# A change to a kernel

A Trainium2 kernel in raw Bass. Each change is traced through the code before it is run; then its result is given, and at the end why.

## The inputs

From the reference program:

~~~python
D_MODEL = 1024
BATCH = 1
SEQ = 512
DEPTH = 1
RET_HEADS = 4
RET_DK = 256
RET_DV = 512
RET_QK = RET_HEADS * RET_DK
RET_V = RET_HEADS * RET_DV
RET_CHUNK = 128
ROPE_BASE = 10000.0
LRU_WIDTH = 1536
LRU_BLOCKS = 8
LRU_BLOCK = LRU_WIDTH // LRU_BLOCKS
CONV_WIDTH = 4
LRU_C = 8.0
N_GROUPS = 4
EXPERTS_PER_GROUP = 8
N_EXPERTS = N_GROUPS * EXPERTS_PER_GROUP
TOP_K = 2
D_EXPERT = 512
MOE_ROWS = 128
IN_WIDTHS = (RET_QK, RET_QK, RET_V, RET_V, LRU_WIDTH, LRU_WIDTH, 2 * D_MODEL)
LN_EPS = 1e-5
DEEPNORM_ALPHA = (2.0 * DEPTH) ** 0.25
DEEPNORM_BETA = (8.0 * DEPTH) ** -0.25
kernel_name = 'hybrid_retention_rglru_hmoe_deepnorm'
~~~

The reference program's inputs, by name, type and shape:

~~~text
x: float32 [1, 512, 1024]
w_in: float32 [1, 1024, 11264]
b_merge: float32 [1, 2048]
conv_w: float32 [1, 4, 1536]
conv_b: float32 [1, 1536]
w_rg_r: float32 [1, 8, 192, 192]
b_rg_r: float32 [1, 1536]
w_rg_i: float32 [1, 8, 192, 192]
b_rg_i: float32 [1, 1536]
lru_lambda: float32 [1, 1536]
w_ret_o: float32 [1, 2048, 1024]
w_lru_o: float32 [1, 1536, 1024]
w_out: float32 [1, 1024, 1024]
ln1_g: float32 [1, 1024]
ln1_b: float32 [1, 1024]
w_group: float32 [1, 1024, 4]
b_group: float32 [1, 4]
w_exp_router: float32 [1, 1024, 32]
b_exp_router: float32 [1, 32]
w_e_gate: float32 [1, 32, 1024, 512]
w_e_up: float32 [1, 32, 1024, 512]
w_e_down: float32 [1, 32, 512, 1024]
ln2_g: float32 [1, 1024]
ln2_b: float32 [1, 1024]
~~~

## The kernel

This version passes the check below. Parts that the changes do not touch are left out, as marked.

~~~python
from contextlib import ExitStack
import numpy as np
import concourse.bass as bass
from concourse import mybir
F32 = mybir.dt.float32
F32R = mybir.dt.float32r
BF16 = mybir.dt.bfloat16
I32 = mybir.dt.int32
ALU = mybir.AluOpType
ACT = mybir.ActivationFunctionType
AX = mybir.AxisListType.X
ds = bass.ds
P = 128
TOKENS, D = 512, 1024
TT = TOKENS // P
KD = D // P
HEADS, DK, DV = 4, 256, 512
WIDTH, BLOCK = 1536, 192
WT = WIDTH // P
GROUPS, PER_GROUP, EXPERTS, FE = 4, 8, 32, 512
OFF_Q, OFF_K, OFF_V = 0, HEADS * DK, 2 * HEADS * DK
OFF_G = OFF_V + HEADS * DV
OFF_U = OFF_G + HEADS * DV
# ... lines 24 to 27 left out
ROWS = 64
BLOCKS = TOKENS // ROWS
MAX_OVERFLOW = (2 * TOKENS) // ROWS - 1
# ... lines 31 to 36 stand in the diff
U_GREC = U_LRU + 24
U_LO = U_GREC + 8
U_QK0 = U_LO + 16
# ... lines 40 to 43 left out
U_OUT = U_RET3 + 4
U_END = U_OUT + 8
MRING = 21
M_END = 6 * EXPERTS
LAST = EXPERTS - 1
def gu_unit(e):
    return 6 * e - 2 if e else 0
def down_unit(e):
    return 6 * e + (8 if e < LAST else 4)
class Unit:
    def __init__(self, base, j=0, i=0, per=0, ring=RING):
        assert per % ring == 0
        self.at = (base, i, per, ring)
# ... lines 57 to 60 left out
    def ahead(self, d):
        base, i, per, ring = self.at
# ... lines 63 to 65 left out
        self.eng, self.sem, self.done, self.more = eng, sem, 0, 0
# ... lines 67 to 69 left out
    def wait(self):
        self.eng.wait_ge(self.sem, self.done + self.more)
# ... lines 72 to 76 left out
def layer(nc, io, out):
    ctx = ExitStack()
    with ctx:
        BASE = 16896
        ctx.enter_context(nc.sbuf_tensor("fence", [P, 53000], F32))
        def at(name, kb, shape, dt=F32):
            return nc.alloc_sbuf_tensor_at(name, shape, dt, offset=BASE + int(kb * 1024))
        def sem(name):
            return ctx.enter_context(nc.semaphore(name))
        bank = ctx.enter_context(nc.psum_tensor("bank", [P, 8, 512], F32))
# ... lines 87 to 100 left out
        inv = at("inv", 193, [P, TOKENS])
# ... lines 102 to 109 left out
        decay = at("decay", 180, [P, HEADS, TOKENS])
# ... lines 111 to 113 left out
        mrg_hi, mrg_lo = at("mrg_hi", 160, [P, KD, TOKENS], F32R), at("mrg_lo", 176, [P, KD, TOKENS], F32R)
        wo_hi = at("wo_hi", 0, [P, 2, KD, D // 2], F32R)
        wo_lo = [at("wo_lo0", 144, [P, KD, D // 2], F32R), at("wo_lo1", 128, [P, KD, D // 2], F32R)]
# ... lines 117 to 123 stand in the diff
        pick = at("pick", 132, [P, TOKENS], F32R)
        y_hi, y_lo = at("y_hi", 134, [P, D // 2], F32R), at("y_lo", 140, [P, D // 2], F32R)
        xg = at("xg", 136, [P, D])
        silu = at("silu", 200, [P, FE // P, ROWS])
        ht, ht_last = at("ht", 201, [P, FE // P, ROWS]), at("ht_last", 202, [P, FE // P, ROWS])
        iota_t = at("iota_t", 142, [P, TOKENS])
        pick_last = at("pick_last", 130, [P, TOKENS], F32R)
        y_hi_last, y_lo_last = at("y_hi_last", 136, [P, D // 2], F32R), at("y_lo_last", 138, [P, D // 2], F32R)
        lists_w = at("lists_w", 203, [P, LIST_COLS], I32)
        bank_x = bank[:, 4, :].rearrange("p (k n) -> p k n", n=ROWS)
        bank_t = bank[:, 5, :].rearrange("p (k n) -> p k n", n=P)
        ln2 = at("ln2", 40, [P, 2, D])
        c = [204.25]
        def small(name, cols, dt=F32, size=4):
            t = at(name, c[0], [P, cols], dt)
            c[0] += (cols * size + 31) // 32 * 32 / 1024
            return t
        ident = small("ident", P)
# ... lines 142 to 147 left out
        stats, mv = small("stats", 12 * TT), small("mv", 2)
        scale_v = small("scale_v", 3)
# ... lines 150 to 157 left out
        def rt(name, shape, dt=F32, size=4):
# ... lines 159 to 167 left out
        ln_rows, rstd = rt("ln_rows", P), rt("rstd", TT)
# ... lines 169 to 181 left out
        list_w_dram = nc.dram_tensor("list_w_dram", [ROWS * LIST_COLS, 1], I32).ap()
        loaded = [sem(f"weights_loaded{k}") for k in range(RING)]
        hi_done, split_done, units_done = sem("hi_done"), sem("split_done"), sem("units_done")
        vec_in, x_in, vec_turned, vec_ready = sem("vec_in"), [sem(f"x_in{t}") for t in range(TT)], sem("vec_turned"), sem("vec_ready")
        ident_ok, xt_turned, xt_hi_ok, xt_split = sem("ident_ok"), sem("xt_turned"), sem("xt_hi_ok"), sem("xt_split")
        lam_e, rate_ok, pads_ok = sem("lam_e"), sem("rate_ok"), sem("pads_ok")
        rg_in, rg_hi_ok, rg_split, rg_done = sem("rg_in"), sem("rg_hi_ok"), sem("rg_split"), sem("rg_done")
        cur_ok, u_out, conv_ok, conv_hi_ok, conv_split = sem("cur_ok"), sem("u_out"), sem("conv_ok"), sem("conv_hi_ok"), sem("conv_split")
        gelu_ok, gates_ok, tanh_ok, decay_ok, sqrt_ok, tail_ok, lru_split = sem("gelu_ok"), sem("gates_ok"), sem("tanh_ok"), sem("decay_ok"), sem("sqrt_ok"), sem("tail_ok"), sem("lru_split")
        grec_ok, lo_ok = sem("grec_ok"), sem("lo_ok")
        tables_in = sem("tables_in")
        roped, qk_hi_ok, qk_split = sem("roped"), sem("qk_hi_ok"), sem("qk_split")
        v_hi_ok, v_split = sem("v_hi_ok"), sem("v_split")
        scored, masked_ok, p_hi_ok, p_split, pv_ok = sem("scored"), sem("masked_ok"), sem("p_hi_ok"), sem("p_split"), sem("pv_ok")
        silu_ok, var_ok, std_ok, rstd_ok, normed_ok = sem("silu_ok"), sem("var_ok"), sem("std_ok"), sem("rstd_ok"), sem("normed_ok")
# ... lines 197 to 205 stand in the diff
        list_set, scattered, lists_in, idx_ok, ovf_ready, x2a_ok = (sem(n) for n in ("list_set", "scattered", "lists_in", "idx_ok", "ovf_ready", "x2a_ok"))
        hot_r_ok, ids_ok, ids_w_ok, first_built, weights_built, first_idx = (sem(n) for n in ("hot_r_ok", "ids_ok", "ids_w_ok", "first_built", "weights_built", "first_idx"))
        first_ready = sem("first_ready")
        m_loaded = [sem(f"m_loaded{k}") for k in range(MRING)]
        m_done = sem("m_done")
        xg_in, xe_turned, xe_ok = sem("xg_in"), sem("xe_turned"), sem("xe_ok")
        gu_out, gu_turned, m_silu, ht_ok = sem("gu_out"), sem("gu_turned"), sem("m_silu"), sem("ht_ok")
        pick_ok, yhi_ok, ylo_ok, z_made, z_added = sem("pick_ok"), sem("yhi_ok"), sem("ylo_ok"), sem("z_made"), sem("z_added")
        ovf_in, cur_w_ok, marks = sem("ovf_in"), sem("cur_w_ok"), sem("marks")
        pe_marks, x_idx_set = sem("pe_marks"), sem("x_idx_set")
        ln2_in = sem("ln2_in")
        f_var, f_std, f_ok, stored = (sem(n) for n in ("f_var", "f_std", "f_ok", "stored"))
        w_in = io["w_in"][0].rearrange("(k p) n -> p k n", p=P)
# ... lines 219 to 227 stand in the diff
            return v.rearrange("a n -> (a n)").partition_broadcast(P)
        block = ctx.enter_context(nc.Block())
        @block.sync
        def _(sp):
            def load(u, dst_cols, src, k):
                sp.wait_ge(split_done, u.n + 1)
                dst = raw[:, u.slot, 0:dst_cols].rearrange("p (k n) -> p k n", k=k)
                sp.dma_start(dst, src).then_inc(loaded[u.slot], 16)
# ... lines 236 to 239 left out
            for name, r, n in vectors:
                src = io[name][0]
                src = src.rearrange("k (t p) -> (k t) p", p=P) if name == "conv_w" else src.rearrange("(t p) -> t p", p=P)
                sp.dma_start(vec_rows[r:r + n, :], src).then_inc(vec_in, 16)
# ... lines 244 to 277 left out
            def load_ret(h, u):
                for j in range(4):
                    rows = w_ret[:, ds(4 * h, 4), 256 * j:256 * j + 256] if not isinstance(h, int) else w_ret[:, 4 * h:4 * h + 4, 256 * j:256 * j + 256]
                    load(u.ahead(j), 1024, rows, 4)
            sp.wait_ge(lru_split, WT + 3)
            sp.wait_ge(conv_split, WT)
            sp.dma_start(rope[:, :, :], io["rope"].rearrange("a p n -> p a n")).then_inc(tables_in, 16)
# ... lines 285 to 292 stand in the diff
                sp.dma_start(ln_rows[r:r + KD, :], io[name][0].rearrange("(k p) -> k p", p=P)).then_inc(router_in, 16)
            load_qk(0, Unit(U_QK0))
            with sp.Fori(0, HEADS - 1) as h:
# ... lines 296 to 298 left out
            load_vg(HEADS - 1, Unit(U_LAST))
            for k in range(KD):
                load_cols(Unit(U_GRET, k), OFF_MERGE + P * k)
            load_ret(HEADS - 1, Unit(U_RET3))
            for k in range(KD):
                u = Unit(U_OUT, k)
                sp.wait_ge(split_done, u.n + 1)
                sp.dma_start(raw[:, u.slot, :], w_out[k]).then_inc(loaded[u.slot], 16)
# ... lines 307 to 313 stand in the diff
                if n == 9:
                    sp.wait_ge(proj_ok, TT)
                if n == 13:
                    sp.wait_ge(proj_ok, 2 * TT)
                if n == 19:
                    sp.wait_ge(x2_ok, TT)
                if n == 20:
# ... lines 321 to 343 stand in the diff
            with sp.If(n_over > 0):
                sp.wait_ge(scattered, 16 * 16)
                for half in (0, ROWS):
                    sp.dma_start(lists[half:half + ROWS, :], list_dram.rearrange("(p n) a -> p (n a)", p=ROWS)).then_inc(lists_in, 16)
                    sp.dma_start(lists_w[half:half + ROWS, :], list_w_dram.rearrange("(p n) a -> p (n a)", p=ROWS)).then_inc(lists_in, 16)
                with sp.Fori(0, MAX_OVERFLOW) as j:
                    with sp.If(n_over > j):
                        e = sp.value_load(ovf_row[0:1, ds(j + 16, 1)], min_val=0, max_val=EXPERTS - 1)
# ... lines 352 to 362 stand in the diff
            sp.wait_ge(stored, 16 * TT)
        @block.gpsimd
        def _(pool):
            steps = Steps(pool, pool_steps)
            pool.memset(ident[:, :], 0.0).then_inc(ident_ok, 1)
            pool.wait_ge(ident_ok, 1)
            pool.affine_select(out=ident[:, :], in_=ident[:, :], compare_op=ALU.not_equal, fill=1.0, base=0,
# ... lines 370 to 373 left out
            pool.dma_start(list_dram.rearrange("(p n) a -> p (n a)", p=P), lists[:, 0:ROWS * LIST_COLS // P]).then_inc(list_empty, 16)
            pool.dma_start(list_w_dram.rearrange("(p n) a -> p (n a)", p=P), lists[:, 0:ROWS * LIST_COLS // P]).then_inc(list_empty, 16)
            pool.wait_ge(ret_out, 8 * HEADS)
            for k in range(KD):
# ... lines 378 to 380 left out
                pool.tensor_tensor(acc[:, k, :], acc[:, k, :], merge[:, k, :], ALU.add).then_inc(acc_ok, 1)
# ... lines 382 to 425 left out
        def _(act):
            def copy(dst, src):
                return act.activation(dst, src, ACT.Copy)
# ... lines 429 to 566 left out
            for k in range(KD):
# ... lines 568 to 570 left out
                act.wait_ge(p_split, 4 * HEADS)
# ... lines 572 to 574 left out
            def split_out_hi(n):
# ... lines 576 to 580 left out
                copy(wo_hi[:, :, n - U_OUT, :], raw[:, u.slot, :].rearrange("p (b n) -> p b n", b=2)).then_inc(hi_done, 1)
            nxt = U_RET3 + 3
            for j in range(4):
# ... lines 584 to 586 left out
                for k in (2 * j, 2 * j + 1):
                    act.wait_ge(merged, k + 1)
                    act.wait_ge(ret_split, 4 * HEADS + 4)
# ... lines 590 to 595 stand in the diff
            def zt_out(n):
                act.wait_ge(z_turned, n + 1)
                if n >= 4:
# ... lines 599 to 617 stand in the diff
            act.wait_ge(x2_stored, 16 * TT)
            for t in range(TT):
                act.activation(x2[:, t, :], x2[:, t, :], ACT.Copy, scale=ALPHA).then_inc(x2a_ok, 1)
            def xe_out(s):
                act.wait_ge(xe_turned, s + 1)
                copy(xe[:, :, :], bank_x[:, :, :]).then_inc(xe_ok, 1)
            def finished(n):
# ... lines 625 to 637 stand in the diff
            act.wait_ge(ovf_ready, 1)
            silu_part(0)
            act.wait_ge(first_ready, 1)
            for e in range(LAST - 1):
                gu_evict(gu_unit(e + 1))
                xe_out(e + 2)
                y_high(down_unit(e), 1, y_hi, first_w[:, e:e + 1])
                silu_part(e + 1)
            gu_evict(gu_unit(LAST))
            silu_part(LAST)
# ... lines 648 to 653 stand in the diff
                with act.Fori(0, MAX_OVERFLOW) as j:
                    with act.If(n_over > j):
                        xe_out(j + EXPERTS)
                        gu_evict(6 * j + M_END)
                        silu_part(j + EXPERTS)
                        act.wait_ge(cur_w_ok, 2 * j + 2)
                        y_high(6 * j + (M_END + 4), 1, y_hi, cur_w[:, 0:1])
            for t in range(TT):
                act.wait_ge(f_var, t + 1)
                act.activation(scale_v[:, 0:1], mv[:, 1:2], ACT.Sqrt).then_inc(f_std, 1)
        @block.vector
        def _(dve):
            step = Steps(dve, dve_steps)
            def tt(dst, a, b, op):
# ... lines 668 to 907 left out
            def split_out_lo(n):
# ... lines 909 to 912 left out
                else:
                    for half in range(2):
                        last = sub(wo_lo[half][:, n - U_OUT, :], raw[:, u.slot, 512 * half:512 * half + 512], wo_hi[:, half, n - U_OUT, :])
                    last.then_inc(split_done, 1)
            nxt = U_RET3 + 3
            dve.wait_ge(gret_ok, KD)
            for j in range(4):
# ... lines 920 to 927 left out
                for k in pair:
                    dve.wait_ge(ret_out, 8 * HEADS + k + 1)
                    tt(acc[:, k, :], acc[:, k, :], g_ret[:, k, :], ALU.add).then_inc(merged, 1)
                for k in pair:
# ... lines 932 to 953 stand in the diff
                step(dve.memset(ones[:, :], 1.0))
                dve.wait_ge(ln_turned, 1)
# ... lines 956 to 958 left out
                step(dve.tensor_reduce(w_sum[:, 36:72], wb3.rearrange("p k n -> p n k"), AX, ALU.add))
                step.wait()
                dve.tensor_reduce(w_sum[:, 0:36], w3.rearrange("p k n -> p n k"), AX, ALU.add).then_inc(w_summed, 1)
            def fold_totals():
                dve.wait_ge(w_totals, 1)
                step(tt(b_rt[:, :], b_rt[:, :], bank[:, 7, 100:136], ALU.add))
                dve.scalar_tensor_tensor(w3, bank[:, 7, 64:100].unsqueeze(1).to_broadcast([P, KD, 36]), -1.0 / D, w3,
# ... lines 966 to 979 stand in the diff
                    if n == 2 * TT:
                        logits(0)
                        logits(1)
                    dve.wait_ge(proj_ok, n)
                    z = x2[:, t, 512 * half:512 * half + 512]
                    dve.scalar_tensor_tensor(z, z, ALPHA, bank[:, t, :], ALU.mult, ALU.add).then_inc(z_ok, 1)
                    dve.wait_ge(z_ok, n)
# ... lines 987 to 1000 stand in the diff
                v3 = vals
                h3 = hot.rearrange("p (t n) -> p t n", t=TT)
                step(dve.tensor_reduce(best, v3, AX, ALU.max))
                step.wait()
                step(tt(h3, v3, wide(best, n), ALU.is_ge))
# ... lines 1006 to 1011 left out
                step(tt(h3, it, wide(red[:, :], n), ALU.is_equal))
# ... lines 1013 to 1078 left out
            dve.scalar_tensor_tensor(addr[:, :], af[:, 8:16], -float(EXPERTS), si, ALU.add, ALU.add).then_inc(addr_ok, 1)
# ... lines 1080 to 1094 left out
            dve.tensor_reduce(ovf_col[:, :], over_s[:, :], AX, ALU.add).then_inc(ovf_ok, 1)
# ... lines 1096 to 1099 left out
            def build_pick(dst, t_col):
                dve.tensor_scalar(dst[:, :], iota_t[:, :], t_col, None, ALU.is_equal).then_inc(pick_ok, 1)
            def h_part(s, dst):
                dve.wait_ge(m_silu, s + 1)
# ... lines 1104 to 1110 stand in the diff
                    if not first:
                        dve.wait_ge(z_added, a + (t - 3))
                    z = x2[:, t, :].rearrange("p (b n) -> p b n", b=2)
                    tt(z, z, bank[:, 2:4, :] if t % 2 == 0 else bank[:, 6:8, :], ALU.add).then_inc(z_added, 1)
# ... lines 1115 to 1132 left out
            with dve.If(n_over > 0):
                dve.wait_ge(lists_in, 64)
                with dve.Fori(0, MAX_OVERFLOW) as j:
                    with dve.If(n_over > j):
                        col = dve.value_load(ovf_row[0:1, ds(j, 1)], min_val=0, max_val=LIST_COLS - 1)
                        dve.tensor_copy(cur_t[:, :], lists[:, ds(col, 1)]).then_inc(cur_w_ok, 1)
                        dve.tensor_copy(cur_w[:, :], lists_w[:, ds(col, 1)].bitcast(F32)).then_inc(cur_w_ok, 1)
                        dve.wait_ge(cur_w_ok, 2 * j + 2)
                        build_pick(pick, cur_t[:, 0:1])
# ... lines 1142 to 1153 stand in the diff
                n = len(pairs)
                for x, (sh, sl, mh, ml) in enumerate(pairs):
                    pe.matmul(dst, sh, mh, start=first and x == 0, stop=False)
                    pe.matmul(dst, sh, ml, start=False, stop=False)
                    ins = pe.matmul(dst, sl, mh, start=False, stop=last and x == n - 1)
# ... lines 1159 to 1161 left out
            def cols_unit(u, b, splitting=False):
                ready(u)
                for k in range(KD):
                    if splitting:
                        pe.wait_ge(xt_split, k + 1)
                    last = products(bank[:, b, :], [(w_hi[:, u.slot, P * k:P * k + P], w_lo[:, u.slot, P * k:P * k + P],
                                                     xt_hi[:, k, :], xt_lo[:, k, :])], k == 0, k == KD - 1)
                last.then_inc(units_done, 1)
# ... lines 1170 to 1180 left out
            for k in range(KD):
                for t in range(TT):
# ... lines 1183 to 1186 left out
                    last = pe.transpose(bank[:, k, P * t:P * t + P], x_rows[:, t, P * k:P * k + P], ident[:, :])
# ... lines 1188 to 1239 left out
            def turn(h):
                pe.wait_ge(normed_ok, 4 * h + 8)
                for j in range(4):
                    pe.wait_ge(silu_ok, 4 * h + j + 1)
                    for t in range(TT):
                        last = pe.transpose(bank[:, 4 + j, P * t:P * t + P], normed[:, t, P * j:P * j + P], ident[:, :])
                    last.then_inc(turned, 1)
            def pe_vg(h, u):
                for m in range(4):
                    ready(u.ahead(m))
                    slot = u.ahead(m).slot
                    for t in range(TT):
                        if m == 0:
                            pe.wait_ge(ret_out, 8 * h + 4 + t + 1)
                        last = products(bank[:, 4 + t, :], [
# ... lines 1255 to 1271 left out
            def pe_ret(h, u):
                pe.wait_ge(ret_split, 4 * h + 8)
                for j in range(4):
                    ready(u.ahead(j))
                    slot = u.ahead(j).slot
                    for k in (2 * j, 2 * j + 1):
                        if k >= 4:
                            pe.wait_ge(ret_out, 8 * h + k - 3 + 8)
                        last = products(bank[:, 4 + k % 4, :], [
# ... lines 1281 to 1283 left out
                    last.then_inc(units_done, 1)
            pe_qk(0, Unit(U_QK0))
            with pe.Fori(0, HEADS - 1) as h:
# ... lines 1287 to 1289 left out
            pe_vg(HEADS - 1, Unit(U_LAST))
            for k in range(KD):
                if k == 4:
                    turn(HEADS - 1)
                pe.wait_ge(normed_ok, 4 * HEADS + 4 if k >= 3 else 4 * HEADS + k + 1)
                if k >= 4:
                    pe.wait_ge(gret_ok, k - 3)
# ... lines 1297 to 1316 stand in the diff
                last.then_inc(routed, 1)
            def project(half, t, ks):
                for k in ks:
                    if half == 0 and t == 0:
                        pe.wait_ge(split_done, U_OUT + k + 1 + RING)
                        pe.wait_ge(mrg_split, k + 1)
                    last = products(bank[:, t, :], [
                        (mrg_hi[:, k, P * t:P * t + P], mrg_lo[:, k, P * t:P * t + P],
                         wo_hi[:, half, k, :], wo_lo[half][:, k, :])], k == 0, k == KD - 1)
                if ks[-1] == KD - 1:
                    last.then_inc(proj_ok, 1)
            pe.wait_ge(gret_ok, KD)
            for t in (0, 1):
                project(0, t, range(6))
            for t in (0, 1):
                project(0, t, range(6, KD))
# ... lines 1333 to 1358 stand in the diff
            keep_warm(16)
            pe.wait_ge(members_ok, 1)
            for t in range(TT + 1):
                dst = bank[:, 7, 32 * t:32 * t + 32]
                for k in range(min(t + 1, TT)):
                    last = pe.matmul(dst, tri_bf[:, :] if k == t else ones_bf[:, :], mem_bf[:, 32 * k:32 * k + 32],
                                     start=k == 0, stop=k == min(t, TT - 1))
            last.then_inc(ranked, 1)
            keep_warm(3)
            pe.wait_ge(z_ok, 2 * TT)
            pe.wait_ge(ids_ok, 1)
            pe.wait_ge(hot_r_ok, 1)
            for j in range(2 * TT):
                for side in (0, ROWS):
                    last = pe.matmul(bank[side:side + ROWS, 3, 0:EXPERTS], hot_r[:, j, :], ids[:, j, :], start=j == 0, stop=j == 2 * TT - 1)
            last.then_inc(first_built, 1)
            pe.wait_ge(ids_w_ok, 1)
            for j in range(2 * TT):
                for side in (0, ROWS):
                    last = pe.matmul(bank[side:side + ROWS, 6, 256:256 + EXPERTS], hot_r[:, j, :], ids_w[:, j, :], start=j == 0, stop=j == 2 * TT - 1)
            last.then_inc(weights_built, 1)
            def turn_x(s):
                pe.wait_ge(xg_in, 16 * s + 16)
# ... lines 1382 to 1390 stand in the diff
            def gate_up_half(half, gate, up):
                for k in range(4):
                    for side, w in ((0, gate), (ROWS, up)):
                        last = pe.matmul(bank[side:side + ROWS, 0, :], xe[:, 4 * half + k, :], w[:, FE * k:FE * k + FE],
                                         start=half == 0 and k == 0, stop=half == 1 and k == 3)
                        if k == 3:
                            last.then_inc(m_done, 1)
            def gate_up(e, half):
                if half == 0:
                    pe.wait_ge(xe_ok, e + 1)
                    if e:
                        pe.wait_ge(gu_out, e)
                n = gu_unit(e) + 2 * half
# ... lines 1404 to 1406 left out
            def turn_gu(s):
                pe.wait_ge(gu_out, s + 1)
                if not (isinstance(s, int) and s == 0):
                    pe.wait_ge(ht_ok, s)
                for k in range(FE // P):
                    last = pe.transpose(bank_t[:, k, :], gu_sb[:, P * k:P * k + P], ident[:, :])
                last.then_inc(gu_turned, 1)
            def down_half(half, h, b, w):
                for k in range(2):
                    for c_ in range(2):
                        last = pe.matmul(bank[ROWS * c_:ROWS * c_ + ROWS, b, :], h[:, 2 * half + k, :],
# ... lines 1418 to 1428 left out
            def combine(a, tiles, sources, first=False):
                for t in tiles:
                    if not (first and t < 2):
                        pe.wait_ge(z_added, a + (t - 1))
                    for x, (choose, high, low) in enumerate(sources):
                        for y in (high, low):
                            for b in range(2):
                                side = ROWS * b
                                last = pe.matmul(bank[:, (2 if t % 2 == 0 else 6) + b, :], choose[side:side + ROWS, P * t:P * t + P],
# ... lines 1438 to 1493 left out
_INS = ['x', 'w_in', 'b_merge', 'conv_w', 'conv_b', 'w_rg_r', 'b_rg_r', 'w_rg_i', 'b_rg_i', 'lru_lambda', 'w_ret_o',
# ... lines 1495 to 1497 left out
    half = DK // 2
    inv = np.float32(10000.0) ** (-np.arange(half, dtype=np.float32) / np.float32(half))
# ... lines 1500 to 1509 left out
    arrays, io = {}, {}
    rope, decay = _tables()
    given = {n: inputs[n] for n in _INS}
    given.update(rope=rope, decay=decay)
# ... lines 1514 to 1516 left out
        io[name] = nc.dram_tensor(f"in_{name}_dram", a.shape, mybir.dt.from_np(a.dtype), kind="ExternalInput").ap()
# ... lines 1518 to 1521 left out
~~~

## The check

Each version is built for the chip and then run in the instruction-level simulator with its race detector on. The run must end, and the outputs must be finite and agree with the reference within bounds. A version can fail by a data race, a semaphore race, a deadlock, NaN or inf, wrong values, a read of memory that it has not written, or a refusal by the build. The simulator fills memory that was never written with NaN and refuses most reads of bytes that still belong to an earlier tile.

## Change 1, to the kernel above

~~~diff
--- before.py
+++ after.py
@@ -31,6 +31,12 @@
 LIST_COLS = BLOCKS * EXPERTS
 OVER = (BLOCKS - 1) * EXPERTS
 NO_ROW = 4096
+TURNS = (0, 1, 2, 4, 3, 5, 6, 7)
+NEAR = 4
+def by_rows(ap):
+    return ap.rearrange("q (p b) -> q b p", b=NEAR)
+def stored_rows(ap):
+    return ap.rearrange("q (b p) -> q b p", b=NEAR)
 V_CONV_W, V_CONV_B, V_BR, V_BI, V_LAM, V_MERGE, V_ROWS = 0, 48, 60, 72, 84, 96, 112
 RING = 4
 U_LRU = 0
@@ -117,7 +123,8 @@
         ln1 = at("ln1", 32, [P, 2, D])
         x2 = at("x2", 64, [P, TT, D])
         z_t = at("z_t", 192, [P, 4, D // 2])
-        w_b, ones, w_sum = at("w_b", 198, [P, KD * 36]), at("ones", 199.125, [P, P]), at("w_sum", 199.625, [P, 72])
+        w_b, ones, w_sum = at("w_b", 192, [P, KD * 36]), at("ones", 193.125, [P, P]), at("w_sum", 193.625, [P, 72])
+        ln1_b_in, ln2_g_in = at("ln1_b_in", 196, [P, D]), at("ln2_g_in", 48, [P, D])
         m_raw = [at(f"m_raw{n}", kb, [P, 2048]) for n, kb in enumerate((80, 88, 96, 104, 112, 120, 40, 48, 56, 0, 8, 144, 152, 160, 168, 176, 184, 16, 24, 32, 192))]
         xe = at("xe", 128, [P, KD, ROWS])
         gu_sb = at("gu_sb", 130, [P, FE])
@@ -197,9 +204,11 @@
         turned, retf_ok, ret_hi_ok, ret_split, ret_out = sem("turned"), sem("retf_ok"), sem("ret_hi_ok"), sem("ret_split"), sem("ret_out")
         gret_ok, acc_ok, merged, mrg_hi_ok, mrg_split = sem("gret_ok"), sem("acc_ok"), sem("merged"), sem("mrg_hi_ok"), sem("mrg_split")
         ln1_in, res_in = sem("ln1_in"), sem("res_in")
+        ln1_ordered, ln2_ordered = sem("ln1_ordered"), sem("ln2_ordered")
         proj_ok, z_ok, x2_var, x2_std, x2_ok = (sem(n) for n in ("proj_ok", "z_ok", "x2_var", "x2_std", "x2_ok"))
         z_turned, zt_ok, routed, x2_stored = sem("z_turned"), sem("zt_ok"), sem("routed"), sem("x2_stored")
         ln_turned, w_summed, w_totals, w_folded = sem("ln_turned"), sem("w_summed"), sem("w_totals"), sem("w_folded")
+        halves_read, logits_ok = sem("halves_read"), sem("logits_ok")
         router_in, consts_ok = sem("router_in"), sem("consts_ok")
         dve_steps, pool_steps = sem("dve_steps"), sem("pool_steps")
         list_empty, exp_ok, members_ok, ranked, ovf_ok, ovf_turned, addr_ok = (sem(n) for n in ("list_empty", "exp_ok", "members_ok", "ranked", "ovf_ok", "ovf_turned", "addr_ok"))
@@ -219,9 +228,9 @@
         w_lru = io["w_lru_o"][0].rearrange("(k p) n -> p k n", p=P)
         w_ret = io["w_ret_o"][0].rearrange("(k p) n -> p k n", p=P)
         w_out = io["w_out"][0].rearrange("(k p) n -> k p n", p=P)
-        w_gate = io["w_e_gate"][0].rearrange("e (a p b) n -> p e a (b n)", p=P, b=2)
-        w_up = io["w_e_up"][0].rearrange("e (a p b) n -> p e a (b n)", p=P, b=2)
-        w_down = io["w_e_down"][0].rearrange("e (k p) n -> p e k n", p=P)
+        w_gate = io["w_e_gate"][0].rearrange("e (a p b) n -> p e a (b n)", p=P, b=NEAR)
+        w_up = io["w_e_up"][0].rearrange("e (a p b) n -> p e a (b n)", p=P, b=NEAR)
+        w_down = io["w_e_down"][0].rearrange("e (h p b) n -> p e h (b n)", p=P, b=2)
         x_view = io["x"][0].rearrange("(t p) d -> t p d", p=P)
         out_view = out[0].rearrange("(t p) d -> t p d", p=P)
         def row(v):
@@ -285,8 +294,10 @@
             sp.dma_start(decay[:, :, :], io["decay"].rearrange("h p n -> p h n")).then_inc(tables_in, 16)
             sp.wait_ge(rg_done, 24 + 6)
             w_rt_v = w_rt[:, :].rearrange("p (k n) -> p k n", k=KD)
-            sp.dma_start(w_rt_v[:, :, 0:GROUPS], io["w_group"][0].rearrange("(k p) n -> p k n", p=P)).then_inc(router_in, 16)
-            sp.dma_start(w_rt_v[:, :, GROUPS:36], io["w_exp_router"][0].rearrange("(k p) n -> p k n", p=P)).then_inc(router_in, 16)
+            for a in range(KD // NEAR):
+                ks, rows_a = slice(NEAR * a, NEAR * a + NEAR), slice(P * NEAR * a, P * NEAR * (a + 1))
+                sp.dma_start(w_rt_v[:, ks, 0:GROUPS], io["w_group"][0][rows_a].rearrange("(p b) n -> p b n", b=NEAR)).then_inc(router_in, 16)
+                sp.dma_start(w_rt_v[:, ks, GROUPS:36], io["w_exp_router"][0][rows_a].rearrange("(p b) n -> p b n", b=NEAR)).then_inc(router_in, 16)
             sp.dma_start(b_rt[:, 0:GROUPS], row(io["b_group"])).then_inc(router_in, 16)
             sp.dma_start(b_rt[:, GROUPS:36], row(io["b_exp_router"])).then_inc(router_in, 16)
             for r, name in ((0, "ln1_g"), (KD, "ln1_b")):
@@ -307,7 +318,8 @@
             sp.wait_ge(split_done, U_END + RING)
             sp.wait_ge(units_done, U_OUT + RING)
             sp.dma_start(ln1[:, 0, :], row(io["ln1_g"])).then_inc(ln1_in, 16)
-            sp.dma_start(ln1[:, 1, :], row(io["ln1_b"])).then_inc(ln1_in, 16)
+            sp.wait_ge(qk_split, 4 * HEADS)
+            sp.dma_start(ln1_b_in[:, :], row(io["ln1_b"])).then_inc(ln1_in, 16)
             sp.dma_start(x2[:, :, :], io["x"][0].rearrange("(t p) d -> p t d", p=P)).then_inc(res_in, 16)
             sp.wait_ge(mrg_split, KD)
             def load_m(n, src):
@@ -321,23 +333,23 @@
                     sp.wait_ge(routed, 2 * TT)
                 if n >= MRING:
                     sp.wait_ge(m_done, n + 1 - MRING)
-                sp.dma_start(m_raw[n % MRING][:, :].rearrange("p (k n) -> p k n", k=2), src).then_inc(m_loaded[n % MRING], 16)
+                sp.dma_start(m_raw[n % MRING][:, :].rearrange("p (k n) -> p k n", k=src.shape[1]), src).then_inc(m_loaded[n % MRING], 16)
             def expert(w, e, k0, k1):
                 return w[:, ds(e, 1), k0:k1, :].rearrange("p e k n -> p (e k) n")
             def load_gate_up(e):
                 for half in range(2):
-                    load_m(gu_unit(e) + 2 * half, expert(w_gate, e, 2 * half, 2 * half + 2))
-                    load_m(gu_unit(e) + 2 * half + 1, expert(w_up, e, 2 * half, 2 * half + 2))
+                    load_m(gu_unit(e) + 2 * half, expert(w_gate, e, half, half + 1))
+                    load_m(gu_unit(e) + 2 * half + 1, expert(w_up, e, half, half + 1))
             def load_down(e):
                 for half in range(2):
-                    load_m(down_unit(e) + half, expert(w_down, e, 2 * half, 2 * half + 2))
+                    load_m(down_unit(e) + half, expert(w_down, e, half, half + 1))
             load_gate_up(0)
             for e in range(LAST):
                 load_gate_up(e + 1)
                 load_down(e)
             load_down(LAST)
-            sp.wait_ge(m_done, M_END - MRING + 4)
-            sp.dma_start(ln2[:, 0, :], row(io["ln2_g"])).then_inc(ln2_in, 16)
+            sp.wait_ge(m_done, M_END - MRING + 5)
+            sp.dma_start(ln2_g_in[:, :], row(io["ln2_g"])).then_inc(ln2_in, 16)
             sp.dma_start(ln2[:, 1, :], row(io["ln2_b"])).then_inc(ln2_in, 16)
             sp.wait_ge(ovf_ready, 1)
             n_over = sp.value_load(ovf_row[0:1, 32:33], min_val=0, max_val=MAX_OVERFLOW)
@@ -352,11 +364,11 @@
                         sp.wait_ge(m_done, 6 * j + M_END)
                         for half in range(2):
                             for x, w in enumerate((w_gate, w_up)):
-                                sp.dma_start(m_raw[2 * half + x][:, :].rearrange("p (k n) -> p k n", k=2),
-                                             expert(w, e, 2 * half, 2 * half + 2)).then_inc(ovf_in, 16)
+                                sp.dma_start(m_raw[2 * half + x][:, :].rearrange("p (k n) -> p k n", k=1),
+                                             expert(w, e, half, half + 1)).then_inc(ovf_in, 16)
                         for half in range(2):
-                            sp.dma_start(m_raw[4 + half][:, :].rearrange("p (k n) -> p k n", k=2),
-                                         expert(w_down, e, 2 * half, 2 * half + 2)).then_inc(ovf_in, 16)
+                            sp.dma_start(m_raw[4 + half][:, :].rearrange("p (k n) -> p k n", k=1),
+                                         expert(w_down, e, half, half + 1)).then_inc(ovf_in, 16)
             for t in range(TT):
                 sp.wait_ge(f_ok, t + 1)
                 sp.dma_start(out_view[t], x2[:, t, :]).then_inc(stored, 16)
@@ -590,6 +602,13 @@
                     act.wait_ge(turned, 4 * HEADS + 4)
                     copy(mrg_hi[:, k, :], acc[:, k, :]).then_inc(mrg_hi_ok, 1)
             assert nxt == U_END
+            def order_rows(dst, given):
+                for a in range(KD // NEAR):
+                    cols = slice(P * NEAR * a, P * NEAR * (a + 1))
+                    last = copy(stored_rows(dst[:, cols]), by_rows(given[:, cols]))
+                return last
+            act.wait_ge(ln1_in, 32)
+            order_rows(ln1[:, 1, :], ln1_b_in).then_inc(ln1_ordered, 1)
             def store_x2(t):
                 act.wait_ge(x2_ok, t + 1)
                 act.dma_start(x2_dram[t * P:(t + 1) * P, :], x2[:, t, :]).then_inc(x2_stored, 16)
@@ -599,19 +618,26 @@
                     act.wait_ge(routed, n - 3)
                 if n == 0:
                     act.wait_ge(qk_split, 4 * HEADS)
+                if n == 2:
+                    act.wait_ge(ln1_ordered, 1)
                 copy(z_t[:, n % 4, :], bank[:, 4 + n % 2, :]).then_inc(zt_ok, 1)
-            for t in range(TT):
-                zt_out(t)
-            for t in range(TT):
-                if t == TT - 1:
-                    store_x2(t - 1)
-                    zt_out(TT + t)
+            def root(t):
                 act.wait_ge(x2_var, t + 1)
                 act.activation(scale_v[:, 0:1], mv[:, 1:2], ACT.Sqrt).then_inc(x2_std, 1)
-                if t < TT - 1:
-                    if t:
-                        store_x2(t - 1)
-                    zt_out(TT + t)
+            for n in range(3):
+                zt_out(n)
+            root(0)
+            zt_out(3)
+            zt_out(4)
+            store_x2(0)
+            root(1)
+            zt_out(5)
+            store_x2(1)
+            root(2)
+            zt_out(6)
+            store_x2(2)
+            zt_out(7)
+            root(3)
             store_x2(TT - 1)
             act.wait_ge(exp_ok, 1)
             act.activation(res[:, 8:28], res[:, 8:28], ACT.Exp).then_inc(exp_ok, 1)
@@ -625,13 +651,14 @@
                 act.wait_ge(m_done, n + 1)
             def gu_evict(n):
                 finished(n + 3)
-                copy(gu_sb[:, :], bank[:, 0, :]).then_inc(gu_out, 1)
+                copy(gu_sb[:, :].rearrange("q (h b p) -> q h b p", b=2, p=P),
+                     bank[:, 0, :].rearrange("q (h p b) -> q h b p", b=2, p=P)).then_inc(gu_out, 1)
             def silu_part(s):
                 act.wait_ge(gu_turned, s + 1)
                 act.activation(silu[:, :, :], bank_t[:, :, 0:ROWS], ACT.Silu).then_inc(m_silu, 1)
             def y_high(n, b, dst, w):
                 finished(n + 1)
-                act.activation(dst[:, :], bank[:, b, :], ACT.Identity, scale=w).then_inc(yhi_ok, 1)
+                act.activation(stored_rows(dst[:, :]), by_rows(bank[:, b, :]), ACT.Identity, scale=w).then_inc(yhi_ok, 1)
             xe_out(0)
             gu_evict(gu_unit(0))
             xe_out(1)
@@ -648,6 +675,8 @@
             y_high(down_unit(LAST - 1), 1, y_hi, first_w[:, LAST - 1:LAST])
             act.wait_ge(gu_turned, LAST + 1)
             y_high(down_unit(LAST), 4, y_hi_last, first_w[:, LAST:LAST + 1])
+            act.wait_ge(ln2_in, 32)
+            order_rows(ln2[:, 0, :], ln2_g_in).then_inc(ln2_ordered, 1)
             act.wait_ge(ovf_ready, 1)
             n_over = act.value_load(ovf_row[0:1, 32:33], min_val=0, max_val=MAX_OVERFLOW)
             with act.If(n_over > 0):
@@ -932,22 +961,27 @@
                     dve.wait_ge(mrg_hi_ok, k + 1)
                     sub(mrg_lo[:, k, :], acc[:, k, :], mrg_hi[:, k, :]).then_inc(mrg_split, 1)
             dve.wait_ge(res_in, 16)
-            dve.wait_ge(ln1_in, 32)
             def half_stats(t, half):
                 step(dve.bn_stats(stats[:, 12 * t + 6 * half:12 * t + 6 * half + 6], x2[:, t, 512 * half:512 * half + 512]))
-            def layer_norm(t, ln, var, std, ok, inv=scale_v[:, 1:2]):
-                xt = x2[:, t, :]
+            def layer_norm(t, ln, mid, start, end, var, std, ok, inv=scale_v[:, 1:2]):
                 step.wait()
                 step(dve.bn_aggr(mv[:, :], stats[:, 12 * t:12 * t + 12]))
                 step.wait()
                 dve.tensor_scalar(mv[:, 1:2], mv[:, 1:2], EPS, None, ALU.add).then_inc(var, 1)
-                if ln is ln1:
-                    dve.wait_ge(z_turned, TT + t + 1)
-                step(dve.scalar_tensor_tensor(xt, xt, mv[:, 0:1], ln[:, 0, :], ALU.subtract, ALU.mult))
+                wide = D // len(mid)
+                for x, m in enumerate(mid):
+                    z, g = (v[:, wide * x:wide * x + wide].rearrange("q (c n) -> q c n", n=512) for v in (x2[:, t, :], ln[:, 0, :]))
+                    step(dve.scalar_tensor_tensor(m, z, mv[:, 0:1], g, ALU.subtract, ALU.mult))
                 dve.wait_ge(std, t + 1)
                 step(dve.reciprocal(inv, scale_v[:, 0:1]))
                 step.wait()
-                dve.scalar_tensor_tensor(xt, xt, inv, ln[:, 1, :], ALU.mult, ALU.add).then_inc(ok, 1)
+                if ln is ln1:
+                    dve.wait_ge(z_turned, TURNS.index(TT + t) + 1)
+                for c_ in range(2):
+                    cols = slice(512 * c_, 512 * c_ + 512)
+                    m = mid[c_][:, 0, :] if len(mid) == 2 else mid[0][:, c_, :]
+                    last = dve.scalar_tensor_tensor(end(x2[:, t, cols]), start(m), inv, end(ln[:, 1, cols]), ALU.mult, ALU.add)
+                last.then_inc(ok, 1)
             w3, wb3 = w_rt[:, :].rearrange("p (k n) -> p k n", k=KD), w_b[:, :].rearrange("p (k n) -> p k n", k=KD)
             def fold_ln():
                 dve.wait_ge(router_in, 96)
@@ -966,14 +1000,14 @@
                                          ALU.mult, ALU.add).then_inc(w_folded, 1)
             lg = logit[:, :].rearrange("p (t n) -> p t n", t=TT)
             def logits(t):
-                dve.wait_ge(routed, TT + t + 1)
-                parts = [bank[:, 7, 0:36]] if t == TT - 1 else [bank[:, 6, 36 * t:36 * t + 36], bank[:, t, 0:36]]
+                dve.wait_ge(routed, TURNS.index(TT + t) + 1)
                 base = b_rt[:, :]
-                for x, part_ap in enumerate(parts):
-                    if x:
-                        step.wait()
-                    step(dve.scalar_tensor_tensor(lg[:, t, :], part_ap, rstd[:, t:t + 1], base, ALU.mult, ALU.add))
+                if t < TT - 1:
+                    step(dve.scalar_tensor_tensor(lg[:, t, :], lg[:, t, :], rstd[:, t:t + 1], base, ALU.mult, ALU.add))
+                    step.wait()
                     base = lg[:, t, :]
+                dst = bank[:, 7, 0:36] if t == TT - 1 else bank[:, 6, 36 * t:36 * t + 36]
+                dve.scalar_tensor_tensor(lg[:, t, :], dst, rstd[:, t:t + 1], base, ALU.mult, ALU.add).then_inc(logits_ok, 1)
             for half in range(2):
                 for t in range(TT):
                     n = TT * half + t + 1
@@ -987,14 +1021,20 @@
                     half_stats(t, half)
                     if n == 2:
                         fold_ln()
-                    if n == 3:
+                    if n == TT:
                         fold_totals()
+                    if n == TT + 1:
+                        dve.wait_ge(routed, 3)
+                        dve.tensor_copy(lg[:, 0:3, :], bank[:, 6, 0:108].rearrange("p (t n) -> p t n", t=3)).then_inc(halves_read, 1)
+                        dve.wait_ge(halves_read, 1)
+                        dve.wait_ge(ln1_ordered, 1)
                     if half:
-                        layer_norm(t, ln1, x2_var, x2_std, x2_ok, rstd[:, t:t + 1])
+                        mid = [bank[:, t - 1:t + 1, :]] if t else [bank[:, 0:1, :], bank[:, 7:8, :]]
+                        layer_norm(t, ln1, mid, by_rows, stored_rows, x2_var, x2_std, x2_ok, rstd[:, t:t + 1])
             logits(2)
             logits(3)
             dve.wait_ge(consts_ok, 1)
-            step.wait()
+            dve.wait_ge(logits_ok, TT)
             def wide(ap, n):
                 return ap.unsqueeze(2).to_broadcast([P, TT, n])
             def first_max(vals, n, iota, best, hot):
@@ -1104,7 +1144,8 @@
                 tt(dst[:, :, :], bank_t[:, :, ROWS:P], silu[:, :, :], ALU.mult).then_inc(ht_ok, 1)
             def y_low(s, b, dst, high, w):
                 dve.wait_ge(yhi_ok, s + 1)
-                dve.scalar_tensor_tensor(dst[:, :], bank[:, b, :], w, high[:, :].bitcast(F32), ALU.mult, ALU.subtract).then_inc(ylo_ok, 1)
+                dve.scalar_tensor_tensor(stored_rows(dst[:, :]), by_rows(bank[:, b, :]), w, stored_rows(high[:, :].bitcast(F32)),
+                                         ALU.mult, ALU.subtract).then_inc(ylo_ok, 1)
             def add_z(a, first=False):
                 for t in range(TT):
                     dve.wait_ge(z_made, a + (t + 1))
@@ -1142,12 +1183,14 @@
                         h_part(j + EXPERTS, ht)
                         y_low(j + EXPERTS, 1, y_lo, y_hi, cur_w[:, 0:1])
                         add_z(4 * j + 4 * LAST)
-            dve.wait_ge(ln2_in, 32)
+            dve.wait_ge(ln2_ordered, 1)
             dve.wait_ge(z_added, 4 * LAST)
             for t in range(TT):
                 half_stats(t, 0)
                 half_stats(t, 1)
-                layer_norm(t, ln2, f_var, f_std, f_ok)
+                mid = bank[:, 0:2, :] if t % 2 == 0 else bank[:, 4:6, :]
+                layer_norm(t, ln2, [mid], lambda v: v.rearrange("q (b p) -> q p b", b=NEAR),
+                           lambda v: v.rearrange("q (p b) -> q p b", b=NEAR), f_var, f_std, f_ok)
         @block.tensor
         def _(pe):
             def products(dst, pairs, first=True, last=True):
@@ -1297,20 +1340,26 @@
                 cols_unit(Unit(U_GRET, k), k % 4)
             pe_ret(HEADS - 1, Unit(U_RET3))
             def turn_z(n):
-                t, half = n % TT, n // TT
-                pe.wait_ge(z_ok, n + 1)
+                t, half = TURNS[n] % TT, TURNS[n] // TT
+                pe.wait_ge(z_ok, TURNS[n] + 1)
                 if n >= 2:
                     pe.wait_ge(zt_ok, n - 1)
                 for k in range(4):
                     last = pe.transpose(bank[:, 4 + n % 2, P * k:P * k + P], x2[:, t, 512 * half + P * k:512 * half + P * k + P], ident[:, :])
                 last.then_inc(z_turned, 1)
             def router(n):
-                t, half = n % TT, n // TT
+                t, half = TURNS[n] % TT, TURNS[n] // TT
                 pe.wait_ge(zt_ok, n + 1)
                 if n == 0:
                     pe.wait_ge(w_folded, 1)
+                if TURNS[n] == TT:
+                    pe.wait_ge(halves_read, 1)
+                if TURNS[n] == TT - 1:
+                    pe.wait_ge(x2_ok, 1)
+                if TURNS[n] == 2 * TT - 2:
+                    pe.wait_ge(logits_ok, 2)
                 one = t == TT - 1
-                dst = bank[:, 7, 0:36] if one else bank[:, t, 0:36] if half else bank[:, 6, 36 * t:36 * t + 36]
+                dst = bank[:, 7, 0:36] if one else bank[:, 6, 36 * t:36 * t + 36]
                 for k in range(4):
                     last = pe.matmul(dst, z_t[:, n % 4, P * k:P * k + P], w_rt[:, 36 * (4 * half + k):36 * (4 * half + k) + 36],
                                      start=k == 0 and not (one and half), stop=k == 3 and (half == 1 or not one))
@@ -1333,26 +1382,24 @@
             pe.wait_ge(ret_out, 8 * HEADS + 8)
             pe.wait_ge(router_in, 96)
             pe.transpose(bank[:, 7, 0:2 * KD], ln_rows[0:2 * KD, :], ident[0:2 * KD, 0:2 * KD]).then_inc(ln_turned, 1)
-            project(0, 2, range(2))
-            turn_z(0)
-            project(0, 2, range(2, 4))
-            turn_z(1)
-            project(0, 2, range(4, KD))
+            for t in (2, 3):
+                project(0, t, range(KD))
             pe.wait_ge(w_summed, 1)
             pe.matmul(bank[:, 7, 64:136], ones[:, :], w_sum[:, :], start=True, stop=True).then_inc(w_totals, 1)
-            project(0, 3, range(2))
-            turn_z(2)
-            project(0, 3, range(2, KD))
-            for n in range(3):
-                router(n)
             for t in range(TT):
                 pe.wait_ge(z_ok, t + 1)
                 project(1, t, range(2))
-                turn_z(TT + t - 1)
-                project(1, t, range(2, KD))
-                router(TT + t - 1)
-            turn_z(2 * TT - 1)
-            router(2 * TT - 1)
+                turn_z((0, 3, 5, 6)[t])
+                if t == 0:
+                    turn_z(1)
+                project(1, t, range(2, 5))
+                if t < 2:
+                    turn_z((2, 4)[t])
+                project(1, t, range(5, KD))
+                for n in ((0, 1, 2), (3,), (4, 5), (6,))[t]:
+                    router(n)
+            turn_z(7)
+            router(7)
             def keep_warm(n):
                 for _ in range(n):
                     pe.matmul(bank[:, 5, 0:P], ident[:, :], ident[:, :], start=True, stop=True)
@@ -1382,9 +1429,8 @@
                 if not (isinstance(s, int) and s == 0):
                     pe.wait_ge(xe_ok, s)
                 pe.sem_inc(pe_marks, 1)
-                rows = xg[0:ROWS, :].rearrange("r (a p b) -> r a b p", p=P, b=2)
                 for k in range(KD):
-                    last = pe.transpose(bank_x[:, k, :], rows[:, k // 2, k % 2, :], ident[0:ROWS, 0:ROWS])
+                    last = pe.transpose(bank_x[:, k, :], xg[0:ROWS, P * k:P * k + P], ident[0:ROWS, 0:ROWS])
                 last.then_inc(xe_turned, 1)
             def loaded_m(n):
                 pe.wait_ge(m_loaded[n % MRING], 16 * (n // MRING + 1))
~~~

### Trace

1. Hunks in order.
- Constants: `TURNS`, `NEAR = 4`, and the views `by_rows` and `stored_rows`.
- Addresses: `w_b`, `ones`, `w_sum` move to 192..194 KB. New are `ln1_b_in` at 196 and `ln2_g_in` at 48.
- Semaphores: `ln1_ordered`, `ln2_ordered`, `halves_read`, `logits_ok`.
- Weight views: gate and up get b=4, down gets b=2.
- Router loads: `w_rt` now comes by four DMAs in (p b) order, inside `for a in range(KD // NEAR)`.
- `ln1_b` goes to `ln1_b_in` after `qk_split`.
- `load_m`, `expert` calls, the ln2 loads with threshold `M_END - MRING + 5`, and the overflow loads.
- ACT: `order_rows`, a reordered zt/root/store sequence, strided copies in `gu_evict` and `y_high`.
- DVE: `layer_norm` writes its middle value to PSUM; `logits`, `halves_read`, `y_low`, final norm.
- PE: `turn_z` and `router` go by `TURNS`, the project interleave changes, and `turn_x` uses contiguous slices.

2. Addresses. `w_b` is 8*36*4 = 1152 B, so 192..193.125. `ones` ends at 193.625 and `w_sum` at about 193.91. `z_t` slot 0 is 192..194. Can `zt_out(0)` overwrite `w_sum` before PE reads it? `turn_z(0)` follows the `w_totals` matmul on PE, MATMULs complete in program order, and `zt_out(0)` waits `z_turned`. That order holds. `ln1_b_in` is 196..200, which is `z_t` slots 2 and 3. `zt_out(2)` waits `ln1_ordered`, so the copy has read it first.

3. Does `ln2_g_in` (48..52) meet live expert weights? It lies in `m_raw[7]`, and `ln2` at 40..48 in `m_raw[6]`. The last units of those slots in 0..191 are 174 (174%21 = 6) and 175. The wait is 192-21+5 = 176, so both units are done.

4. Expert order. `layer_norm` for ln1 passes start=`by_rows`, end=`stored_rows`, so x2[b*128+p] within a half takes m[4p+b]. `ln1[:, 1]` is stored the same way by `order_rows`; `ln1[:, 0]` stays natural and multiplies natural z. `w_gate` block b of half a holds row 512a+4p+b, and `turn_x` takes columns 128k of the stored row. These agree. `w.rearrange` with k=1 gives one run of 2048, the slot's size.

5. Down order. `gu_evict` sends (h p b) to (h b p), so block 2h+b holds features 256h+2p+b. `w_down` "(h p b)" matches. The y copies read by rows and write stored, and z is added to stored x2. The final norm's start takes (b p) as p b, and end writes (p b). That returns the natural order, and `ln2[:, 0]` is stored while `ln2[:, 1]` is natural. All consistent.

6. Turns and deadlock. Trip t=0: PE turns n=0,1,2 and routes three, so `routed` reaches 3. `turn_z(2)` needs `zt_ok` 1, which ACT gives. In t=1 `turn_z(3)` is TURNS 4 and needs `z_ok` 5, which follows project(1,0). DVE at n=5 waits `routed` 3, then `halves_read`; `router(3)` waits that. The norm for t=0 waits `z_turned` 4, given by `turn_z(3)`. `router(4)` (TURNS 3) waits `x2_ok` 1, whose `root(0)` comes after `zt_out(2)`. At n=8, `logits(1)` waits `routed` 6, given in trip t=2 before project(1,3) ends. `router(6)` waits `logits_ok` 2. No cycle appears.

7. PSUM of the middle value: t=0 uses banks 0 and 7. Bank 7 was read by `fold_totals` earlier on DVE, and `router(4)` into bank 7 waits `x2_ok` 1. For t=1 the banks are 0 and 1, whose projections DVE has consumed; t=3 uses banks 2 and 3. `project(1, t, ...)` writes bank t, which DVE has consumed before its norm. The fp32 writes are legal.

8. Router loads, count of increments. The loop runs a=0,1 and issues two DMAs each: 4*16 = 64. `b_rt` adds two, giving 96. The `ln_rows` loop adds two, giving 128. Before, it was 2+2+2 = 6 DMAs, 96. Which waits read it? DVE's `fold_ln` still has `dve.wait_ge(router_in, 96)` and PE has `pe.wait_ge(router_in, 96)`. Neither changed. All eight DMAs are issued by SP with no wait between them.

9. Does 96 of 128 order anything? The Trainium skill's DMA page says completion is not FIFO per issuing engine, and that with DMAs in flight sharing a semaphore the early completions of one may fill another's count. Thus, taken alone, the wait can be satisfied by any six DMAs' worth of engine increments. Even were they to land in issue order, 96 would be met before the two `ln_rows` DMAs, yet PE next does `pe.transpose(bank[:, 7, 0:2 * KD], ln_rows[...])`. DVE reads `w_rt` and `b_rt` on the same threshold. Could a later wait cover them? SP waits for `split_done` and `units_done` before later loads, and no printed line waits for `router_in` at 128. Taken alone, the wait for 96 does not show which of the eight loads have landed.

10. Router values. `w_rt` block k of half a now holds row 512a+4p+b. `turn_z` still transposes `x2[:, t, 512 * half + P * k: ...]`, natural z from before the norm, so lane p of block k is feature 512*half+128k+p. At half 0, k=0, p=1 it pairs feature 1 with weight row 4. `ln_rows` also stays "(k p) -> k p". The logits would be wrong, and tokens go to wrong experts. This is certain on any schedule, but seen only when outputs are compared.

11. Weighing. Two faults stand: the stale 96 against 128 increments, and the permuted router weights. The detector meets the wait in `fold_ln` or before the `ln_rows` transpose, long before the outputs exist. The stale threshold holds in the code on every schedule. A report as a data race on `ln_rows` or `w_rt` is the near alternative, and wrong values follow if the detector stays silent. Forecast: a semaphore race on `router_in`.

Verdict before the run: it fails with a semaphore race (chance of passing: 2 in 100).

### Result

The version failed with a semaphore race.

~~~text
SemaphoreRace: The program ends on core 0 but no engine of the core is ordered after these semaphore increments. Wait for each on core 0 before the program ends (a plain Pool drain also waits for Pool's own DMAs):
  semaphore $184 router_in: SP (I-440) (incremented it to 112), SP (I-441) (incremented it to 128)
~~~

## Trying a fix

Steps 8 and 9 found it: increments to 112 and 128, likely the `ln_rows` DMAs (I-440, I-441), exceed both waits of 96 on `router_in`. Step 10's order fault comes from the same loop, so restoring its two original loads repairs count and values together; raised waits would mend only the count.

~~~diff
--- before.py
+++ after.py
@@ -295,8 +295,6 @@
             sp.wait_ge(rg_done, 24 + 6)
             w_rt_v = w_rt[:, :].rearrange("p (k n) -> p k n", k=KD)
-            for a in range(KD // NEAR):
-                ks, rows_a = slice(NEAR * a, NEAR * a + NEAR), slice(P * NEAR * a, P * NEAR * (a + 1))
-                sp.dma_start(w_rt_v[:, ks, 0:GROUPS], io["w_group"][0][rows_a].rearrange("(p b) n -> p b n", b=NEAR)).then_inc(router_in, 16)
-                sp.dma_start(w_rt_v[:, ks, GROUPS:36], io["w_exp_router"][0][rows_a].rearrange("(p b) n -> p b n", b=NEAR)).then_inc(router_in, 16)
+            sp.dma_start(w_rt_v[:, :, 0:GROUPS], io["w_group"][0].rearrange("(k p) n -> p k n", p=P)).then_inc(router_in, 16)
+            sp.dma_start(w_rt_v[:, :, GROUPS:36], io["w_exp_router"][0].rearrange("(k p) n -> p k n", p=P)).then_inc(router_in, 16)
             sp.dma_start(b_rt[:, 0:GROUPS], row(io["b_group"])).then_inc(router_in, 16)
             sp.dma_start(b_rt[:, GROUPS:36], row(io["b_exp_router"])).then_inc(router_in, 16)
~~~

Six DMAs now raise `router_in` to exactly 96, so both waits cover every increment. Router block k again pairs with the natural z of `turn_z` and with `ln_rows`, while the expert reordering stays. The first fault could still hide wrong outputs; the trace found the orders over the moved `w_b` and `ones`, and over the PSUM banks of the new norm, sound, so a pass is likely. Chance of passing: 85 in 100.

The patched version passed the check.

The run confirms that six DMAs and waits for 96 end ordered, with outputs within bounds; it was not run on a chip. It does not test step 10 alone, since one edit mended both faults. The patch cures the fault and gives up the change's router loads in (p b) order. Waits for 128 in `fold_ln` and on PE would mend the count only. That the increments to 112 and 128 are the `ln_rows` DMAs rests on issue order.

## Why change 1 failed

The rule that decides the case comes from the message: each semaphore increment by a DMA must have some engine ordered after it before the program ends. Before the change, six DMAs raised `router_in` to 96, the full count that both waits ask for. After it, eight DMAs raise it to 128, and nothing is ordered after the last two increments.

On a chip too (not run), the wait for 96 of 128 does not by itself show that the loads behind it have landed. The DMA page of the Trainium skill says that DMAs sharing a semaphore can fill each other's counts, so a partial count does not show that any particular load has landed.

The trace in hindsight. The forecast before the first run was right. Step 8 decided it, and step 9 adds that no printed line waits for 128, which the message bears out.

Step 11 is false in "The detector meets the wait in `fold_ln` or before the `ln_rows` transpose, long before the outputs exist": the message is given when "The program ends" and concerns increments that nothing is ordered after. Step 9's early filling of the count is not what the message reports.

Step 10's wrong values were not shown by any run. Its arithmetic holds: at half 0, k=0, p=1, feature 1 meets weight row 4. The patched version does not have that fault.

To carry over. When a load is split into several DMAs on one semaphore, multiply the new number of DMAs on that semaphore by 16. Some engine must be ordered after that whole count before the program ends, and each wait must ask for a count that proves that the loads read behind it have landed, unless another wait already proves it. When a weight's row view changes, check that the operand it multiplies is in the same order at that point.
